# A change to a kernel

A Trainium2 kernel in raw Bass for eight cores. Each change is traced through the code before it is run; then its result is given, and at the end why.

## The inputs

From the reference program:

~~~python
D_MODEL = 1024
BATCH = 1
SEQ = 2048
DEPTH = 1
N_MIXERS = 3
D_FF = 4 * D_MODEL
RMS_EPS = 1e-6
NEG_INF = -1e30
NUM_BUCKETS = 32
REL_MAX_DISTANCE = 2048
DA_HEAD_DIM = 64
DA_HEADS = D_MODEL // (2 * DA_HEAD_DIM)
DA_Q_BLOCK = 128
LRU_WIDTH = D_MODEL
LRU_BLOCK_WIDTH = 256
LRU_BLOCKS = LRU_WIDTH // LRU_BLOCK_WIDTH
CONV_WIDTH = 4
LRU_C = 8.0
DIL_HEAD_DIM = 64
DIL_HEADS = D_MODEL // DIL_HEAD_DIM
DIL_PATTERNS = ((128, 1), (512, 4), (2048, 16))
DIL_GROUPS = len(DIL_PATTERNS)
BAND_BLOCK = 128
N_BIAS_COLS = 2 * DA_HEADS
kernel_name = 'hybrid_diffattn_rglru_dilated_adaln'
_drawn_inputs = setup_inputs
def setup_inputs(seed: int = 0) -> dict:
    key = jax.random.key(seed)
    ks = iter(jax.random.split(key, 40))
    n_a = len(range(0, DEPTH, N_MIXERS))
    n_b = len(range(1, DEPTH, N_MIXERS))
    n_c = len(range(2, DEPTH, N_MIXERS))
    D, W = D_MODEL, LRU_WIDTH
    def nrm(shape, scale):
        return jax.random.normal(next(ks), shape, jnp.float32) * scale
    def gain(shape):
        return 1.0 + nrm(shape, 0.05)
    inp = {}
    inp['x'] = nrm((BATCH, SEQ, D), 1.0)
    inp['c'] = nrm((BATCH, D), 1.0)
    inp['rel_bias'] = nrm((NUM_BUCKETS, N_BIAS_COLS), 0.5)
    inp['w_ada'] = nrm((DEPTH, D, 6 * D), 0.5 * D ** -0.5)
    inp['b_ada'] = nrm((DEPTH, 6 * D), 0.02)
    inp['norm_mix'] = gain((DEPTH, D))
    inp['norm_mlp'] = gain((DEPTH, D))
    inp['mlp_w1'] = nrm((DEPTH, D, D_FF), D ** -0.5)
    inp['mlp_w2'] = nrm((DEPTH, D_FF, D), D_FF ** -0.5)
    inp['da_w_qkv'] = nrm((n_a, D, 3 * D), D ** -0.5)
    inp['da_w_o'] = nrm((n_a, D, D), D ** -0.5)
    inp['da_q_gain'] = gain((n_a, DA_HEAD_DIM))
    inp['da_k_gain'] = gain((n_a, DA_HEAD_DIM))
    inp['da_lam_q1'] = nrm((n_a, DA_HEAD_DIM), 0.1)
    inp['da_lam_k1'] = nrm((n_a, DA_HEAD_DIM), 0.1)
    inp['da_lam_q2'] = nrm((n_a, DA_HEAD_DIM), 0.1)
    inp['da_lam_k2'] = nrm((n_a, DA_HEAD_DIM), 0.1)
    inp['da_sub_gain'] = gain((n_a, 2 * DA_HEAD_DIM))
    inp['lru_w_in'] = nrm((n_b, D, 2 * W), D ** -0.5)
    inp['lru_conv_w'] = nrm((n_b, CONV_WIDTH, W), CONV_WIDTH ** -0.5)
    inp['lru_conv_b'] = nrm((n_b, W), 0.02)
    inp['lru_w_x'] = nrm((n_b, LRU_BLOCKS, LRU_BLOCK_WIDTH, LRU_BLOCK_WIDTH), LRU_BLOCK_WIDTH ** -0.5)
    inp['lru_b_x'] = nrm((n_b, W), 0.02)
    inp['lru_w_a'] = nrm((n_b, LRU_BLOCKS, LRU_BLOCK_WIDTH, LRU_BLOCK_WIDTH), LRU_BLOCK_WIDTH ** -0.5)
    inp['lru_b_a'] = nrm((n_b, W), 0.02)
    a_c = jax.random.uniform(next(ks), (n_b, W), jnp.float32, minval=0.9, maxval=0.999)
    a0 = a_c ** (1.0 / LRU_C)
    inp['lru_a_param'] = jnp.log(a0) - jnp.log1p(-a0)
    inp['lru_w_out'] = nrm((n_b, W, D), W ** -0.5)
    inp['dil_w_qkv'] = nrm((n_c, D, DIL_GROUPS * 3 * D), D ** -0.5)
    inp['dil_w_o'] = nrm((n_c, D, D), D ** -0.5)
    inp['dil_q_gain'] = gain((n_c, DIL_HEAD_DIM))
    inp['dil_k_gain'] = gain((n_c, DIL_HEAD_DIM))
    return inp
def setup_inputs(seed=0):
    import zlib
    import numpy as np
    out = dict(_drawn_inputs(seed))
    spreads = {}
    factors = {'norm_mix': 8.0,
     'da_q_gain': 8.0,
     'da_k_gain': 8.0,
     'da_lam_q1': 8.0,
     'da_lam_k1': 28.46,
     'da_lam_q2': 8.0,
     'da_lam_k2': 8.0,
     'da_sub_gain': 4.732,
     'norm_mlp': 3.26}
    for name, (base, spread) in spreads.items():
        noise = np.random.default_rng([zlib.crc32(name.encode()), seed]).standard_normal(out[name].shape)
        drawn = base * np.exp(spread * noise) if base else spread * noise
        out[name] = __import__('jax').numpy.asarray(drawn.astype(out[name].dtype))
    for name, factor in factors.items():
        out[name] = (out[name] * factor).astype(out[name].dtype)
    return out
~~~

## The kernel

This version passes the check below. Parts that the changes do not touch are left out, as marked.

~~~python
import itertools
import math
from contextlib import ExitStack
import concourse.bass as bass
import numpy as np
from concourse import mybir
F32 = mybir.dt.float32
F32R = mybir.dt.float32r
ALU = mybir.AluOpType
ACT = mybir.ActivationFunctionType
CORES = 8
P = 128
D = 1024
S = 2048
F = 4 * D
DB = D // P
HD = 64
HEADS = D // (2 * HD)
BANK = 512
OWN = S // CORES
# ... lines 21 to 24 left out
BUCKETS = 32
REL_MAX = 2048
MASK = 1e30
DIAG = CORES * (P - 1) + S + CORES
# ... lines 29 to 32 left out
FB = FC // P
LAMBDA = 8 * DB + 3
VECTORS = LAMBDA + 4
def f32(ap):
    return ap.bitcast(F32)
# ... lines 38 to 47 left out
class Scratch:
    def __init__(self, nc):
        def dram(name, shape):
            return nc.dram_tensor(name, shape, F32, kind="Internal").ap()
        self.gates = dram("gates", (2, D))
        self.bias_row = dram("bias_row", (2 * HEADS, DIAG))
# ... lines 54 to 56 left out
class Persist:
    def __init__(self, nc, ctx):
        def sb(name, shape, dt=F32):
            return ctx.enter_context(nc.sbuf_tensor(name, shape, dt))
        self.ident = sb("ident", [P, P])
# ... lines 62 to 66 left out
        self.mod = sb("mod", [P, 6 * DB])
        self.affine = sb("affine", [P, 2, DB])
        self.c_silu = sb("c_silu", [P, DB])
        self.neg_lambda = sb("neg_lambda", [P, 1])
        self.columns = sb("columns", [P, VECTORS])
        self.b_ada = self.columns[:, 0:6 * DB]
        self.norm_gain = self.columns[:, 6 * DB:8 * DB].rearrange("p (n b) -> p n b", b=DB)
        self.q_gain, self.k_gain, self.sub_gain = (self.columns[:, n:n + 1] for n in range(8 * DB, LAMBDA))
class Shared:
    def __init__(self, nc, ctx, ahead):
        def sem(name):
            return ctx.enter_context(nc.semaphore(name))
# ... lines 79 to 95 left out
        self.wo_in = [sem(f"wo_in{h}") for h in range(HEADS)]
    def in_turn(self, ctx, *uses):
        tensors = []
        for n, use in enumerate(uses):
            with ExitStack() as earlier:
                of = ctx if n == len(uses) - 1 else earlier
# ... lines 102 to 148 left out
def projection_units():
    units, normed = [], 0
    for chunk, (kind, half) in enumerate((("v", 0), ("k", 0), ("k", 1), ("q", 0), ("q", 1), ("v", 1))):
        tiles = TILES if kind == "q" else S // P
        for t in range(tiles):
            units.append(Unit(len(units), normed, chunk, kind, half * (BANK // P), t, t == 0, t == tiles - 1))
            normed += kind != "v"
    return units
def keep_busy(nc, keep, ps, n):
    for _ in range(n):
        nc.tensor.matmul(ps, keep.ones[:], keep.ident[:], start=True, stop=True)
def project(nc, ins, keep, scr, shared):
    GT = BANK
    GN = GT // P
    GROUPS = S // GT
    HB = DB // 2
# ... lines 165 to 170 stand in the diff
    LJ = LATE_N // P
    PARTS = 4
    RAW = DB // 2
    ROWS = -(-DIAG // BANK)
    MAPS = BANK // HD
    COLUMN = {"k": D, "q": 0, "v": 2 * D}
    PEND = 7
    SPREAD_AFTER = 8
# ... lines 179 to 184 stand in the diff
    HAND_ON = units[-8].n
    TOKENS = S // P
    lasts = [u.n for u in units if u.last]
# ... lines 188 to 190 left out
    LATE_AT |= {n: (1 + k // 2, k % 2 * HB, k % 2 * HB + HB) for k, n in enumerate(halves[:2 * (LATES - 1)])}
    LATE_SUM_AFTER = {n + (2 if n < TOKENS else 1): m for n, (m, start, stop) in LATE_AT.items() if stop == DB}
    LATE_LOAD_AT = {max(n - 2, TOKENS - 3): [] for n in LATE_AT}
    for n, (m, start, stop) in LATE_AT.items():
        if start == 0:
            LATE_LOAD_AT[max(n - 2, TOKENS - 3)].append(m)
# ... lines 197 to 200 left out
    with ExitStack() as ctx:
        def sb(name, shape, dt=F32, of=ctx):
            return of.enter_context(nc.sbuf_tensor(name, shape, dt))
        def pb(name, shape):
            return ctx.enter_context(nc.psum_tensor(name, shape, F32))
        def sem(name):
            return ctx.enter_context(nc.semaphore(name))
        with ExitStack() as first_use:
            sb("h_hi_front", [P, DB, HALF], of=first_use)
            row = sb("row", [2 * HEADS, DIAG], of=first_use)
# ... lines 211 to 219 stand in the diff
        with ExitStack() as second_use:
            whole_low = sb("squares_lo", [P, TILES, DB, HALF], of=second_use)
        with ExitStack() as first_use:
            sb("h_lo_front", [P, DB, HALF], of=first_use)
            ada = sb("ada_early", [P, ADA_BUFS, HB, BANK], of=first_use)
# ... lines 225 to 239 left out
        ps_t = [pb(f"ps_q{i}", [P, BANK]) for i in range(2)]
        ps_b = pb("ps_b", [P, BANK])
        ps_mod = pb("ps_mod", [P, 6 * DB])
        ps_vec = ps[2]
        c_in = sem("c_in")
        rel_in = sem("rel_in")
        small_in = sem("small_in")
        hot_in = sem("hot_in")
        ada_in = [sem(f"ada_in{i}") for i in range(ADA_BUFS)]
# ... lines 249 to 253 left out
        row_out = sem("row_out")
        const_ok = sem("const_ok")
        ident_ok = sem("ident_ok")
# ... lines 257 to 267 stand in the diff
        xsq_ok = sem("xsq_ok")
        xsum_ok = sem("xsum_ok")
        own_ok = sem("own_ok")
# ... lines 271 to 285 left out
        ss_ok = sem("ss_ok")
        sd_ok = sem("sd_ok")
        rs_ok = sem("rs_ok")
# ... lines 289 to 295 stand in the diff
        early_acc = (acc[:].rearrange("p h n -> p (h n)"), kn[:])
        def columns(chunk):
            u = next(u for u in units if u.chunk == chunk)
            return slice(COLUMN[u.kind] + u.head * P, COLUMN[u.kind] + u.head * P + BANK)
# ... lines 300 to 336 left out
                          ).then_inc((x_next_in if g >= 2 else x_in)[half], 16)
        with nc.Block() as block:
            @block.sync
# ... lines 340 to 347 stand in the diff
                def store(u):
                    tokens = slice(u.tile * P, (u.tile + 1) * P)
                    heads = slice(u.head, u.head + BANK // P)
                    if u.kind == "v":
                        sp.wait_ge(whole_ok, u.n + 1)
                        to = scr.v[heads, :, u.tile].rearrange("h p e -> p h e")
                    else:
                        sp.wait_ge(qk_ok, u.of_kind + 1)
                        to = (scr.k if u.kind == "k" else scr.q)[heads, :, tokens].rearrange("h p s -> p h s")
# ... lines 357 to 361 left out
                    sp.dma_start(to, output_of(u).rearrange("p (h e) -> p h e", e=P)).then_inc(done_out[u.n % 2], 16)
                def hand_on():
                    for i in range(2):
                        sp.wait_ge(done_out[i], 16 * (LAST_V // 2))
                    sp.wait_ge(mod_mm, EARLY + LATES)
                    shared.load_q(sp, scr, 0)
                    sp.wait_ge(w_lo_ok, W_CHUNKS * DB)
# ... lines 369 to 375 stand in the diff
                    shared.load_k(sp, scr, 1)
                    for half in range(2):
                        shared.load_v(sp, scr, 0, half)
                    shared.load_bias(sp, scr, 1)
                with nc.allow_non_contiguous_dma(reason="a column of a small vector"):
                    sp.dma_start(ccol[:, 0, :], ins["c"][0].rearrange("(b p) -> p b", p=P)).then_inc(c_in, 16)
                for half in range(2):
# ... lines 383 to 385 left out
                    for d in range(half * RAW, (half + 1) * RAW):
                        sp.dma_start(raw(d), w_v[:, d, columns(0)]).then_inc(w_in[d // 2], 16)
                for half in range(2):
                    load_x(sp, 1, half)
                for n in range(ADA_BUFS, 2 * EARLY):
                    load_ada(n)
                for u in units:
                    if u.n >= 2:
                        store(units[u.n - 2])
                    if u.n == HAND_ON:
                        hand_on()
                        sp.wait_ge(exp_a, 3)
                        for n, first in enumerate((2 * DB, 5 * DB)):
                            sp.dma_start(scr.gates[n].rearrange("(b p) -> b p", p=P), kn[first:first + DB, 0:P]
                                         ).then_inc(shared.gates_out, 16)
                for u in units[-2:]:
# ... lines 402 to 419 stand in the diff
                    if chunk > W_CHUNKS - 3:
                        for d in range(0, DB, 2):
# ... lines 422 to 432 stand in the diff
                        load_x(pool, g, half)
                load_w(1)
                for u in units:
# ... lines 436 to 443 left out
            @block.scalar
            def _(act):
                def load_small():
# ... lines 447 to 464 stand in the diff
                    nc.scalar.copy(row[:, n * BANK:n * BANK + w], ps_t[n % 2][0:2 * HEADS, 0:w]).then_inc(row_ok, 1)
                def scaled_hi(g, d):
                    if d % HB == 0:
# ... lines 468 to 471 left out
                        if g == 0:
                            act.wait_ge(affine_ok, d // HB + 1)
                    nc.scalar.activation(group(h_hi, g, d), x_part(d), ACT.Copy, scale=keep.affine[:, 0, d:d + 1]
                                         ).then_inc(hhi_ok, 1)
                def split(chunk, d):
# ... lines 477 to 479 left out
                    nc.scalar.copy(w_hi[:, d], raw_of(chunk, d)).then_inc(w_hi_ok, 1)
                def held(u):
                    act.wait_ge(unit_mm, u.n + 1)
                    nc.scalar.copy(pend(u), ps[u.n % 4][:]).then_inc(pend_ok, 1)
# ... lines 484 to 487 left out
                def x_deviations(n):
                    act.wait_ge(root_mm, n + 1)
                    at = slice(n * GN, n * GN + GN) if n < GROUPS else slice(TOKENS, TOKENS + TILES)
                    nc.scalar.activation(root[:, at], ps_t[0][:, at], ACT.Sqrt, bias=keep.eps[:], scale=1.0 / D
                                         ).then_inc(xsd_ok, 1)
                def shift_copy(chunk):
# ... lines 494 to 496 left out
                    nc.scalar.copy(shift_b[:], ps_b[:]).then_inc(shift_all, 1)
# ... lines 498 to 500 left out
                def deviations(u):
                    at = u.of_kind % 2
                    act.wait_ge(ss_ok, u.of_kind + 1)
                    nc.scalar.activation(ms[:, at], ms[:, at], ACT.Sqrt, bias=keep.eps[:], scale=1.0 / HD
                                         ).then_inc(sd_ok, 1)
                def gained(u):
                    act.wait_ge(t_mm, u.of_kind + 1)
                    stored(act, u)
                    gain = keep.k_gain if u.kind == "k" else keep.q_gain
# ... lines 510 to 527 stand in the diff
                    for d in range(half * HB, (half + 1) * HB):
                        scaled_hi(0, d)
                        split(0, d)
# ... lines 531 to 545 left out
                    act.wait_ge(xsum_ok, SUMS * 2)
                    for d in range(half * HB, (half + 1) * HB):
                        scaled_hi(2, d)
# ... lines 549 to 555 stand in the diff
                for d in range(DB):
                    if d in (0, 4):
                        for n in range(2):
# ... lines 559 to 563 left out
                for u in units[TOKENS - 1:]:
# ... lines 565 to 580 left out
                    if u.n == LAST_V + 5:
                        act.wait_ge(lam_mm, 1)
                        nc.scalar.activation(lam[:, 2:4], ps_b[:, 0:2], ACT.Exp).then_inc(exp_a, 1)
                        nc.scalar.copy(kn[0:6 * DB, 0:P], ps_t[0][0:6 * DB, 0:P]).then_inc(exp_a, 1)
            @block.vector
            def _(dve):
                def sum_early(m):
                    if m >= 2:
                        dve.wait_ge(mod_mm, m - 1)
                    out = early_acc[m % 2]
                    for b in range(DB):
                        n = 2 * m + b // HB
                        if b % HB == 0:
                            dve.wait_ge(ada_in[n % ADA_BUFS], 16 * (n // ADA_BUFS + 1))
                        c, w = keep.c_silu[:, b:b + 1], ada[:, n % ADA_BUFS, b % HB]
# ... lines 596 to 602 stand in the diff
                    if u.n not in LATE_AT:
                        return
                    m, start, stop = LATE_AT[u.n]
                    out, w = acc[:, m % 2], late[:, m % 2]
                    for b in range(start, stop)[blocks]:
                        c = keep.c_silu[:, b:b + 1]
                        if b == 0:
                            dve.wait_ge(late_in[m % 2], 16 * (m // 2 + 1))
                            dve.wait_ge(mod_mm, EARLY + max(m - 1, 0))
# ... lines 612 to 621 stand in the diff
                    nc.vector.tensor_tensor(keep.mod[:, at], ps_b[:, cols], keep.b_ada[:, at], ALU.add).then_inc(mod_d, 1)
                    dve.wait_ge(mod_d, 2 + half)
                    nc.vector.scalar_tensor_tensor(out=keep.affine[:, 0, cols], in0=keep.mod[:, at], scalar=1.0,
                                                   in1=keep.norm_gain[:, 0, cols], op0=ALU.add, op1=ALU.mult
                                                   ).then_inc(affine_ok, 1)
                def shifts(half):
                    dve.wait_ge(mod_mm, 2 + half + 1)
                    at = slice(half * HB, (half + 1) * HB)
                    nc.vector.tensor_tensor(keep.mod[:, at], ps_mod[:, at], keep.b_ada[:, at], ALU.add).then_inc(mod_d, 1)
                    dve.wait_ge(mod_d, 4 + half)
                def scaled_lo(g, d):
                    dve.wait_ge(hhi_ok, DB * g + d + 1)
                    nc.vector.scalar_tensor_tensor(out=group(h_lo, g, d), in0=x_part(d), scalar=keep.affine[:, 0, d:d + 1],
                                                   in1=f32(group(h_hi, g, d)), op0=ALU.mult, op1=ALU.subtract
                                                   ).then_inc(hlo_ok, 1)
                def x_sums(g):
# ... lines 638 to 641 left out
                    nc.vector.tensor_tensor(low, low, high, ALU.add).then_inc(xsum_ok, 1)
                    dve.wait_ge(xsum_ok, SUMS * g + 1)
                    nc.vector.tensor_tensor(low[:, 0:2], low[:, 0:2], low[:, 2:4], ALU.add).then_inc(xsum_ok, 1)
                    dve.wait_ge(xsum_ok, SUMS * g + 2)
                    nc.vector.tensor_tensor(summed(g), low[:, 0], low[:, 1], ALU.add).then_inc(xsum_ok, 1)
# ... lines 647 to 650 left out
                def split(chunk, d):
                    dve.wait_ge(w_hi_ok, chunk * DB + d + 1)
                    nc.vector.tensor_tensor(w_lo[:, d], raw_of(chunk, d), f32(w_hi[:, d]), ALU.subtract).then_inc(w_lo_ok, 1)
                def shifted(chunk, blocks):
                    out = shifts_of(chunk)
                    for d in blocks:
                        shift = keep.mod[:, d:d + 1]
                        loaded(dve, chunk, d)
                        if d == 0:
                            if chunk == W_CHUNKS - 2:
                                dve.wait_ge(mod_mm, EARLY + LATES)
# ... lines 662 to 673 left out
                def whole(u):
# ... lines 675 to 686 left out
                    src = pend(u) if u.n < PEND else ps[u.n % 4][:]
# ... lines 688 to 690 left out
                def sums(u):
# ... lines 692 to 694 left out
                    nc.vector.tensor_reduce(ms[:, u.of_kind % 2], ps[u.n % 4][:].rearrange("p (g d) -> p g d", d=HD),
                                            mybir.AxisListType.X, ALU.add).then_inc(ss_ok, 1)
# ... lines 697 to 699 left out
                def scaled(u):
                    dve.wait_ge(rs_ok, u.of_kind + 1)
                    maps = lambda a: a.rearrange("p (g d) -> p g d", d=HD)
                    nc.vector.tensor_tensor(maps(kn[:]), maps(kn[:]),
                                            ms[:, u.of_kind % 2].rearrange("p (g b) -> p g b", b=1).to_broadcast([P, MAPS, HD]),
                                            ALU.mult).then_inc(kn_ok, 1)
                def rest_of_modulation():
                    dve.wait_ge(mod_mm, EARLY + LATES)
                    nc.vector.tensor_tensor(keep.mod[:, 2 * DB:], ps_mod[:, 2 * DB:], keep.b_ada[:, 2 * DB:], ALU.add
                                            ).then_inc(mod_d, 1)
                    dve.wait_ge(mod_d, 6)
                    nc.vector.scalar_tensor_tensor(out=keep.affine[:, 1, :], in0=keep.mod[:, 4 * DB:5 * DB], scalar=1.0,
                                                   in1=keep.norm_gain[:, 1, :], op0=ALU.add, op1=ALU.mult)
                    first, second = (keep.columns[0:HD, LAMBDA + n:LAMBDA + 4:2] for n in range(2))
                    nc.vector.tensor_tensor(lam[0:HD, 0:2], first, second, ALU.mult).then_inc(mod_d, 1)
                def lambda_all():
                    dve.wait_ge(exp_a, 2)
                    nc.vector.scalar_tensor_tensor(out=keep.neg_lambda[:], in0=lam[:, 3:4], scalar=-LAMBDA_INIT,
                                                   in1=lam[:, 2:3], op0=ALU.add, op1=ALU.subtract)
                nc.vector.memset(keep.eps[:], EPS)
                nc.vector.memset(keep.one[:], 1.0)
# ... lines 721 to 744 stand in the diff
                sum_early(1)
                affine(1)
                for d in range(HB, DB):
                    scaled_lo(0, d)
                    split(0, d)
# ... lines 750 to 755 stand in the diff
                sum_early(3)
                x_sums(1)
                for d in range(DB):
# ... lines 759 to 765 left out
                for u in units:
# ... lines 767 to 790 left out
                    if normed:
# ... lines 792 to 797 left out
                        sum_late(u, slice(3, HB))
# ... lines 799 to 812 left out
            @block.tensor
            def _(pe):
                def bias_row(n):
# ... lines 816 to 828 stand in the diff
                        to = ps_b if m < 2 else ps_mod
                        at = m % 2 * EJ + j
                        mm = nc.tensor.matmul(to[:, at:at + 1], early_acc[m % 2][:, j * P:(j + 1) * P], keep.one[:],
# ... lines 832 to 838 stand in the diff
                        mm = nc.tensor.matmul(ps_mod[:, at:at + 1], acc[:, m % 2, j * P:(j + 1) * P], keep.one[:],
                                              start=True, stop=True)
                    mm.then_inc(mod_mm, 1)
                def spread_shift(chunk):
# ... lines 843 to 845 left out
                    nc.tensor.matmul(ps_b[:], keep.ones[:], shifts_of(chunk), start=True, stop=True).then_inc(shift_mm, 1)
                def square_sums(g):
# ... lines 848 to 850 left out
                    for k in range(GN):
                        at = g * GN + k
                        mm = nc.tensor.matmul(ps_t[0][:, at:at + 1], summed(g)[:, k * P:(k + 1) * P], keep.one[:],
                                              start=True, stop=True)
                    mm.then_inc(root_mm, 1)
                def own_square_sums():
                    pe.wait_ge(own_ok, GROUPS)
                    pe.wait_ge(xsd_ok, GROUPS)
                    for t in range(TILES):
                        at = TOKENS + t
                        mm = nc.tensor.matmul(ps_t[0][:, at:at + 1], own_sum[:, t], keep.one[:], start=True, stop=True)
                    mm.then_inc(root_mm, 1)
                def gates_and_lambda():
                    pe.wait_ge(mod_d, 6)
                    pe.wait_ge(qk_ok, units[LAST_V - 1].of_kind + 1)
                    nc.tensor.transpose(ps_t[0][0:6 * DB, 0:P], keep.mod[:], keep.ident[:])
                    pe.wait_ge(mod_d, 7)
# ... lines 868 to 870 left out
                def block_of(u, d):
# ... lines 872 to 875 left out
                    for k, (h, w) in enumerate(((h_hi, w_hi), (h_hi, w_lo), (h_lo, w_hi))):
                        mm = nc.tensor.matmul(ps[u.n % 4][:], h[:, half, d, tokens], w[:, d], start=(d == 0 and k == 0),
                                              stop=(d == DB - 1 and k == 2))
                    return mm
                def product(u):
# ... lines 881 to 887 left out
                    for d in range(DB):
# ... lines 889 to 892 left out
                        mm = block_of(u, d)
                        if u.last:
                            mm.then_inc(w_free, 1)
# ... lines 896 to 898 left out
                    else:
                        mm.then_inc(unit_mm, 1)
                def transposes(u):
# ... lines 902 to 906 left out
                    square = (keep.mirror if u.kind == "q" else keep.ident)[:]
                    for k in range(BANK // P):
                        at = slice(k * P, (k + 1) * P)
# ... lines 910 to 925 stand in the diff
                    pe.wait_ge(hlo_ok, d + 1)
                    pe.wait_ge(w_lo_ok, d + 1)
                    for u in units[:4]:
# ... lines 929 to 934 stand in the diff
                        early_columns(SUM_AFTER[u.n])
                    if u.n in ROOTS_AFTER:
                        square_sums(ROOTS_AFTER[u.n])
# ... lines 938 to 954 left out
def attend(nc, ins, keep, scr, shared, ahead, o_all, dens):
# ... lines 956 to 985 left out
        at = (0 if tile else S) + c * BANK
        return slice(at, at + BANK)
    wo_v = ins["da_w_o"][0].rearrange("(h p) n -> h p n", p=P)
    with ExitStack() as ctx:
        def sb(name, shape, dt=F32):
            return ctx.enter_context(nc.sbuf_tensor(name, shape, dt))
        def pb(name, shape):
            return ctx.enter_context(nc.psum_tensor(name, shape, F32))
        def sem(name):
            return ctx.enter_context(nc.semaphore(name))
# ... lines 996 to 1002 left out
        ps_t = [pb(f"ps_t{i}", [P, BANK]) for i in range(2)]
# ... lines 1004 to 1030 left out
        with nc.Block() as block:
            @block.sync
            def _(sp):
# ... lines 1034 to 1042 left out
                def load_wo(half):
                    sp.wait_ge(add_ok, 2 * N * (HEADS - 1 + half))
# ... lines 1045 to 1066 left out
                for n, gate in enumerate((shared.gate1, ahead.gate2)):
                    sp.dma_start(gate[:], scr.gates[n:n + 1].to_broadcast([P, D])).then_inc(shared.gates_in, 16)
            @block.tensor
            def _(pe):
                def scores(n):
# ... lines 1072 to 1078 left out
                    cols = slice(tile * P, (tile + 1) * P)
                    keys = slice(c * BANK, (c + 1) * BANK)
                    for m in range(2):
                        at = slice(m * HD, (m + 1) * HD)
                        mm = nc.tensor.matmul(ps_s[n % 2][:, m], q[at, h % 2, cols], shared.k[h % 2][at, keys],
                                              start=True, stop=True)
                    mm.then_inc(s_mm, 1)
                def transposes(n):
# ... lines 1087 to 1092 left out
                    for k in range(QB):
                        at = start + k * P
                        rows = seen(tile, c * QB + k)
                        mm = nc.tensor.transpose(ps_t[n % 2][:, k * P:k * P + rows],
                                                 sc[0:rows, h % 2, 0, at:at + P], keep.ident[0:rows, 0:rows])
                    mm.then_inc(t_mm, 1)
                def values(n):
# ... lines 1100 to 1107 left out
                    for kb in range(c * QB, (c + 1) * QB):
                        cols = slice(0, OWN - kb * (P // CORES))
                        mm = nc.tensor.matmul(ps_o[h % 2][:, cols], shared.values_of(h)[:, kb], p[:, kb, cols], start=(kb == 0),
                                              stop=(kb == KB - 1))
                    mm.then_inc(pv_mm, 1)
                def mean_square(h):
                    pe.wait_ge(osq_ok, h + 1)
                    for t in range(TILES):
                        mm = nc.tensor.matmul(ps_o[h % 2][:, t:t + 1], o_sq[:, t * P:(t + 1) * P], keep.mean_e[:], start=True,
                                              stop=True)
                    mm.then_inc(var_mm, 1)
# ... lines 1119 to 1140 left out
            def _(act):
# ... lines 1142 to 1148 left out
                def weights(n):
# ... lines 1150 to 1155 left out
                    nc.scalar.copy(p[:, c * QB:(c + 1) * QB, at:at + rows],
                                   ps_t[n % 2][:].rearrange("p (k q) -> p k q", q=P)[:, :, 0:rows]).then_inc(p_ok, 1)
# ... lines 1158 to 1168 left out
                def variance(h):
                    act.wait_ge(var_mm, h + 1)
                    nc.scalar.copy(shared.var[:, h], ps_o[h % 2][:, 0:TILES]).then_inc(var_out, 1)
                def output_weights_hi(h):
                    act.wait_ge(shared.wo_in[h], 16)
                    act.wait_ge(s_mm, N * (HEADS - 1))
                    nc.scalar.copy(shared.wo_part(0, h), shared.wo_raw[0][:, h]).then_inc(wohi_ok, 1)
# ... lines 1176 to 1178 left out
                def normed_hi():
                    act.wait_ge(on_ok, 1)
                    nc.scalar.copy(head_cols(shared.o_hi, 0), head_cols(o_all, 0)).then_inc(ohi_ok, 1)
# ... lines 1182 to 1204 left out
            def _(pool):
                def output_weights_lo(h):
                    pool.wait_ge(wohi_ok, h + 1)
                    nc.gpsimd.tensor_tensor(shared.wo_part(1, h), shared.wo_raw[0][:, h], f32(shared.wo_part(0, h)),
                                            ALU.subtract).then_inc(wolo_ok, 1)
# ... lines 1210 to 1212 left out
            def _(dve):
# ... lines 1214 to 1235 left out
                def weigh_on(n):
# ... lines 1237 to 1239 left out
                    nc.vector.scalar_tensor_tensor(out=coef[:, i, 1:2], in0=dens[:, tile, h:h + 1],
                                                   scalar=keep.neg_lambda[:], in1=coef[:, i, 0:1], op0=ALU.mult,
                                                   op1=ALU.mult).then_inc(coef_ok, 1)
                def combine(n):
# ... lines 1244 to 1248 left out
                    nc.vector.scalar_tensor_tensor(out=a, in0=b, scalar=coef[:, 1 - tile, 1:2], in1=a, op0=ALU.mult,
                                                   op1=ALU.add).then_inc(comb_ok, 1)
                def mean_squares():
                    den = dens[:].rearrange("p t h -> p h t")
                    nc.vector.scalar_tensor_tensor(out=shared.den_sq[:], in0=den, scalar=EPS, in1=den, op0=ALU.mult,
                                                   op1=ALU.mult).then_inc(den_ok, 1)
# ... lines 1255 to 1297 left out
def roots_as_diagonals(nc, keep, shared, g):
    ident = keep.ident[:].rearrange("p (b n) -> p b n", b=1)
# ... lines 1300 to 1302 left out
class Ahead:
    RAWS = 2
    def place(self, nc, ctx, ins):
        def sb(name, shape, dt=F32):
            return ctx.enter_context(nc.sbuf_tensor(name, shape, dt))
        def sem(name):
            return ctx.enter_context(nc.semaphore(name))
# ... lines 1310 to 1326 left out
def mix(nc, keep, o_all, dens, shared, ins, ahead):
    GROUPS = HEADS // GH
    LAST = 5
    HB = DB // 2
    halves = [slice(n * BANK, (n + 1) * BANK) for n in range(D // BANK)]
    with ExitStack() as ctx:
        def sb(name, shape, dt=F32):
            return ctx.enter_context(nc.sbuf_tensor(name, shape, dt))
        def pb(name, shape):
            return ctx.enter_context(nc.psum_tensor(name, shape, F32))
        def sem(name):
            return ctx.enter_context(nc.semaphore(name))
# ... lines 1339 to 1375 left out
        with nc.Block() as block:
# ... lines 1377 to 1514 left out
            def _(pe):
# ... lines 1516 to 1521 left out
                def output(h, t, n):
# ... lines 1523 to 1527 left out
                    for k, (o, w) in enumerate(((o_hi, wo_hi), (o_hi, wo_lo), (o_lo, wo_hi))):
                        mm = nc.tensor.matmul(ps_y[t][:, halves[n]], o[:, h, rows], w[:, halves[n]],
# ... lines 1530 to 1540 left out
                def transposes(t):
                    pe.wait_ge(xn_ok, t + 1)
                    for half in range(2):
                        if t:
                            pe.wait_ge(hf_second if half else hf_first, t)
                        for d in range(half * HB, (half + 1) * HB):
                            mm = nc.tensor.transpose(ps_g[half][:, d % HB * P:(d % HB + 1) * P], xn[:, d * P:(d + 1) * P],
# ... lines 1548 to 1560 left out
def mlp(nc, ahead, out):
# ... lines 1562 to 1565 left out
    with ExitStack() as ctx:
        def sb(name, shape, dt=F32):
            return ctx.enter_context(nc.sbuf_tensor(name, shape, dt))
        def pb(name, shape):
            return ctx.enter_context(nc.psum_tensor(name, shape, F32))
        def sem(name):
            return ctx.enter_context(nc.semaphore(name))
# ... lines 1573 to 1590 left out
        with nc.Block() as block:
# ... lines 1592 to 1666 left out
            def _(pe):
                def hidden(i):
                    pe.wait_ge(w1lo_ok, i + 1)
                    for fb in range(FB):
# ... lines 1671 to 1673 left out
                        cols = slice(fb * P, (fb + 1) * P)
                        for d in range(DB):
                            for k, (w, h) in enumerate(((w1_hi, ahead.h_hi), (w1_hi, ahead.h_lo), (w1_lo, ahead.h_hi))):
                                mm = nc.tensor.matmul(ps_h[n % (2 * FB)][:, 0:OWN], w[i % 2][:, d, cols], h[:, d],
                                                      start=(d == 0 and k == 0), stop=(d == DB - 1 and k == 2))
                        mm.then_inc(h_mm, 1)
                def second(i):
# ... lines 1681 to 1683 left out
                    for t in range(TILES):
                        rows = slice(t * P, (t + 1) * P)
                        for n, at in enumerate(halves):
                            for fb in range(FB):
                                for k, (g, w) in enumerate(((g_hi, w2_hi), (g_hi, w2_lo), (g_lo, w2_hi))):
                                    mm = nc.tensor.matmul(ps_y[t][:, at], g[:, i % 2, fb, rows], w[i % 2][:, fb, at],
# ... lines 1690 to 1701 left out
        keep = Persist(nc, ctx)
# ... lines 1703 to 1716 left out
def build_program(nc, shapes):
    ins = {name: nc.dram_tensor(f"in_{name}", shape, F32, kind="ExternalInput").ap() for name, shape in shapes.items()}
# ... lines 1719 to 1722 left out
def own_tokens(core):
    row = np.arange(OWN)
# ... lines 1725 to 1731 left out
    for core in range(CORES):
# ... lines 1733 to 1741 left out
    for core in range(CORES):
        out[0, own_tokens(core)] = r.results[core]["out"]
    return out
~~~

## The check

Each version is built for the chip and then run in the instruction-level simulator with its race detector on. The run must end, and the outputs must be finite and agree with the reference within bounds. A version can fail by a data race, a semaphore race, a deadlock, NaN or inf, wrong values, a read of memory that it has not written, or a refusal by the build. The simulator fills memory that was never written with NaN and refuses most reads of bytes that still belong to an earlier tile.

## Change 1, to the kernel above

~~~diff
--- before.py
+++ after.py
@@ -165,6 +165,7 @@
     ADA_BUFS = 4
     EARLY_COLUMN = (D, D + BANK, 0, BANK)
     EARLY = len(EARLY_COLUMN)
+    SUMMED = EARLY - 1
     EJ = BANK // P
     LATE_N = 256
     LATES = 4 * D // LATE_N
@@ -179,6 +180,8 @@
     SUM_AFTER = {6: 2, 7: 3}
     ROOTS_AFTER = {5: 0, 7: 1, 10: 2, 13: 3}
     SUMS = 3
+    GAINS = 8 * DB
+    ROWS_FIRST = 3
     units = projection_units()
     W_CHUNKS = units[-1].chunk + 1
     LAST_V = units[-1].n - (S // P - 1)
@@ -211,9 +214,9 @@
             rel = sb("rel", [BUCKETS + 1, 2 * HEADS], of=first_use)
             rel_hi = sb("rel_hi", [BUCKETS + 1, 2 * HEADS], F32R, of=first_use)
             rel_lo = sb("rel_lo", [BUCKETS + 1, 2 * HEADS], F32R, of=first_use)
-            hot_r = sb("hot_r", [BUCKETS + 1, 2, BANK], F32R, of=first_use)
-            hot = sb("hot", [BUCKETS + 1, DIAG], of=first_use)
-            vectors = sb("vectors", [VECTORS, P], of=first_use)
+            hot = sb("hot", [BUCKETS + 1, DIAG], F32R, of=first_use)
+            vectors = sb("vectors", [GAINS, P], of=first_use)
+            gains = sb("gains", [VECTORS - GAINS, P], of=first_use)
         with ExitStack() as second_use:
             whole_h = sb("pend", [P, TILES, DB, HALF], of=second_use)
         h_hi = sb("h_hi", [P, TILES, DB, HALF], F32R)
@@ -257,11 +260,14 @@
         exp_a = sem("exp_a")
         first_d = sem("first_d")
         lam_mm = sem("lam_mm")
-        hot_ok = sem("hot_ok")
         row_mm = sem("row_mm")
         row_ok = sem("row_ok")
         vec_mm = sem("vec_mm")
+        gains_in = sem("gains_in")
+        gains_mm = sem("gains_mm")
+        gains_ok = sem("gains_ok")
         acc_ok = sem("acc_ok")
+        half_mm = sem("half_mm")
         mod_mm = sem("mod_mm")
         mod_d = sem("mod_d")
         affine_ok = sem("affine_ok")
@@ -289,7 +295,8 @@
         kn_ok = sem("kn_ok")
         t_mm = sem("t_mm")
         qk_ok = sem("qk_ok")
-        SMALL = 4 + 2 * 6
+        SMALL = 3
+        GAIN_LOADS = 1 + 2 * 6
         ada_v = ins["w_ada"][0].rearrange("(b p) n -> p b n", p=P)
         x_v = ins["x_t"].rearrange("(b p) s -> p b s", p=P)
         w_v = ins["da_w_qkv"][0].rearrange("(b p) n -> p b n", p=P)
@@ -340,8 +347,12 @@
             def _(sp):
                 def load_ada(n):
                     m, half = divmod(n, 2)
-                    if n >= ADA_BUFS:
-                        sp.wait_ge(acc_ok, DB * ((n - ADA_BUFS) // 2) + HB * (half + 1))
+                    if n == ADA_BUFS:
+                        sp.wait_ge(half_mm, 1)
+                    elif n == ADA_BUFS + 1:
+                        sp.wait_ge(mod_mm, 1)
+                    elif n > ADA_BUFS:
+                        sp.wait_ge(acc_ok, HB * (half + 1))
                     at = slice(EARLY_COLUMN[m], EARLY_COLUMN[m] + BANK)
                     sp.dma_start(ada[:, n % ADA_BUFS], ada_v[:, half * HB:(half + 1) * HB, at]
                                  ).then_inc(ada_in[n % ADA_BUFS], 16)
@@ -369,7 +380,7 @@
                     sp.wait_ge(shift_ok, W_CHUNKS * DB)
                     shared.load_k(sp, scr, 0)
                     sp.wait_ge(row_out, 16)
-                    sp.wait_ge(acc_ok, (EARLY + LATES) * DB)
+                    sp.wait_ge(acc_ok, (SUMMED + LATES) * DB)
                     shared.load_bias(sp, scr, 0)
                     shared.load_q(sp, scr, 1)
                     sp.wait_ge(unit_mm, HAND_ON)
@@ -402,18 +413,27 @@
                     store(u)
             @block.gpsimd
             def _(pool):
+                def load_gains():
+                    loads = [(gains[2:3], ins["da_sub_gain"])]
+                    pairs = ("da_q_gain", "da_k_gain", None, "da_lam_q1", "da_lam_k1", "da_lam_q2", "da_lam_k2")
+                    for n, name in enumerate(pairs):
+                        for half in range(2 if name else 0):
+                            loads.append((gains[n:n + 1, half * HD:half * HD + HD], ins[name]))
+                    assert len(loads) == GAIN_LOADS
+                    for to, src in loads:
+                        pool.dma_start(to, src).then_inc(gains_in, 16)
                 def load_late(m):
                     if m < 2:
                         pool.wait_ge(hlo_ok, DB * GROUPS)
                         pool.wait_ge(xsum_ok, SUMS * GROUPS)
                     else:
-                        pool.wait_ge(acc_ok, DB * (EARLY + m - 1))
+                        pool.wait_ge(acc_ok, DB * (SUMMED + m - 1))
                     at = slice(2 * D + m * LATE_N, 2 * D + (m + 1) * LATE_N)
                     pool.dma_start(late[:, m % 2], ada_v[:, :, at]).then_inc(late_in[m % 2], 16)
                 def load_w(chunk):
                     before = chunk - 2 if chunk == W_CHUNKS - 1 else chunk - 1
                     if chunk == W_CHUNKS - 2:
-                        pool.wait_ge(acc_ok, DB * (EARLY + LATES))
+                        pool.wait_ge(acc_ok, DB * (SUMMED + LATES))
                     else:
                         pool.wait_ge(w_lo_ok, (before + 1) * DB)
                         pool.wait_ge(shift_ok, (before + 1) * DB)
@@ -422,11 +442,13 @@
                             pool.wait_ge(w_next_in[d // 2], 32 * (chunk - 1))
                     for d in range(DB):
                         pool.dma_start(raw_of(chunk, d), w_v[:, d, columns(chunk)]).then_inc(w_next_in[d // 2], 16)
+                pool.dma_start(hot[:], ins["buckets"].bitcast(F32R)).then_inc(hot_in, 16)
                 for n, (square, base, step) in enumerate(((keep.ident, 0, -1), (keep.mirror, 1 - P, 1))):
                     nc.gpsimd.memset(square[:], 0.0).then_inc(ident_ok, 1)
                     pool.wait_ge(ident_ok, 2 * n + 1)
                     nc.gpsimd.affine_select(out=square[:], in_=square[:], compare_op=ALU.not_equal, fill=1.0,
                                             base=base, pattern=[[step, P]], channel_multiplier=1).then_inc(ident_ok, 1)
+                load_gains()
                 pool.wait_ge(ada_in[ADA_BUFS - 1], 16 * 2)
                 for g in range(2, GROUPS):
                     for half in range(2):
@@ -447,18 +469,10 @@
                     row = lambda a: a.rearrange("(b p) -> b p", p=P)
                     loads = [(vectors[0:6 * DB], row(ins["b_ada"][0])),
                              (vectors[6 * DB:7 * DB], row(ins["norm_mix"][0])),
-                             (vectors[7 * DB:8 * DB], row(ins["norm_mlp"][0])),
-                             (vectors[8 * DB + 2:8 * DB + 3], ins["da_sub_gain"])]
-                    pairs = ("da_q_gain", "da_k_gain", None, "da_lam_q1", "da_lam_k1", "da_lam_q2", "da_lam_k2")
-                    for n, name in enumerate(pairs):
-                        for half in range(2 if name else 0):
-                            loads.append((vectors[8 * DB + n:8 * DB + n + 1, half * HD:half * HD + HD], ins[name]))
+                             (vectors[7 * DB:8 * DB], row(ins["norm_mlp"][0]))]
                     assert len(loads) == SMALL
                     for to, src in loads:
                         act.dma_start(to, src).then_inc(small_in, 16)
-                def round_hot(n):
-                    w = min(BANK, DIAG - n * BANK)
-                    nc.scalar.copy(hot_r[:, n % 2, 0:w], hot[:, n * BANK:n * BANK + w]).then_inc(hot_ok, 1)
                 def bias_row(n):
                     w = min(BANK, DIAG - n * BANK)
                     act.wait_ge(row_mm, n + 1)
@@ -510,18 +524,12 @@
                     nc.scalar.activation(done[:, u.n % 2], ps_t[u.of_kind % 2][:], ACT.Copy, scale=gain[:]
                                          ).then_inc(qk_ok, 1)
                 act.dma_start(rel[0:BUCKETS, :], ins["rel_bias"]).then_inc(rel_in, 16)
-                act.dma_start(hot[:], ins["buckets"]).then_inc(hot_in, 16)
+                load_small()
                 act.wait_ge(const_ok, 1)
                 act.wait_ge(c_in, 16)
                 nc.scalar.activation(ccol[:, 1, :], ccol[:, 0, :], ACT.Exp, scale=-1.0).then_inc(exp_a, 1)
-                load_small()
-                act.wait_ge(hot_in, 16)
-                for n in range(2):
-                    round_hot(n)
                 for n in range(ROWS):
                     bias_row(n)
-                    if n + 2 < ROWS:
-                        round_hot(n + 2)
                 act.wait_ge(row_ok, ROWS)
                 act.dma_start(scr.bias_row, row[:]).then_inc(row_out, 16)
                 for half in range(2):
@@ -549,7 +557,7 @@
                 held(units[PEND - 1])
                 x_deviations(1)
                 for half in range(2):
-                    act.wait_ge(acc_ok, DB * EARLY)
+                    act.wait_ge(acc_ok, DB * SUMMED)
                     x_squares(2, half)
                 shift_copy(0)
                 x_deviations(2)
@@ -596,7 +604,7 @@
                         if b == 0:
                             a = nc.vector.tensor_scalar(out, w, c, None, ALU.mult)
                         else:
-                            dve.wait_ge(acc_ok, m * DB + b)
+                            dve.wait_ge(acc_ok, (m - 1) * DB + b)
                             a = nc.vector.scalar_tensor_tensor(out=out, in0=w, scalar=c, in1=out, op0=ALU.mult, op1=ALU.add)
                         a.then_inc(acc_ok, 1)
                 def sum_late(u, blocks):
@@ -612,10 +620,22 @@
                             dve.wait_ge(root_mm, GROUPS)
                             a = nc.vector.tensor_scalar(out, w[:, b], c, None, ALU.mult)
                         else:
-                            dve.wait_ge(acc_ok, (EARLY + m) * DB + b)
+                            dve.wait_ge(acc_ok, (SUMMED + m) * DB + b)
                             a = nc.vector.scalar_tensor_tensor(out=out, in0=w[:, b], scalar=c, in1=out, op0=ALU.mult,
                                                                op1=ALU.add)
                         a.then_inc(acc_ok, 1)
+                def first_affine():
+                    dve.wait_ge(half_mm, 1)
+                    at, cols = slice(DB, DB + HB), slice(0, HB)
+                    nc.vector.tensor_tensor(keep.mod[:, at], ps_b[:, cols], keep.b_ada[:, at], ALU.add).then_inc(first_d, 1)
+                    dve.wait_ge(first_d, 7)
+                    dve.wait_ge(mod_mm, 1)
+                    nc.vector.tensor_tensor(keep.mod[:, at], keep.mod[:, at], ps_b[:, D // P:D // P + HB], ALU.add
+                                            ).then_inc(mod_d, 1)
+                    dve.wait_ge(mod_d, 2)
+                    nc.vector.scalar_tensor_tensor(out=keep.affine[:, 0, cols], in0=keep.mod[:, at], scalar=1.0,
+                                                   in1=keep.norm_gain[:, 0, cols], op0=ALU.add, op1=ALU.mult
+                                                   ).then_inc(affine_ok, 1)
                 def affine(half):
                     dve.wait_ge(mod_mm, half + 1)
                     at, cols = slice(DB + half * HB, DB + (half + 1) * HB), slice(half * HB, (half + 1) * HB)
@@ -721,24 +741,22 @@
                 nc.vector.memset(keep.mean_e[:], 1.0 / P)
                 nc.vector.memset(keep.ones[:], 1.0)
                 nc.vector.memset(rel[BUCKETS:BUCKETS + 1, :], MASK).then_inc(const_ok, 1)
+                dve.wait_ge(rel_in, 16)
+                nc.vector.tensor_scalar(rel[0:BUCKETS, :], rel[0:BUCKETS, :], -1.0, None, ALU.mult).then_inc(first_d, 1)
+                dve.wait_ge(first_d, 1)
+                nc.vector.tensor_copy(rel_hi[:], rel[:]).then_inc(first_d, 1)
+                dve.wait_ge(first_d, 2)
+                nc.vector.tensor_tensor(rel_lo[:], rel[:], f32(rel_hi[:]), ALU.subtract).then_inc(first_d, 1)
                 dve.wait_ge(exp_a, 1)
                 nc.vector.tensor_scalar(ccol[:, 1, :], ccol[:, 1, :], 1.0, None, ALU.add).then_inc(first_d, 1)
-                dve.wait_ge(first_d, 1)
+                dve.wait_ge(first_d, 4)
                 nc.vector.reciprocal(ccol[:, 1, :], ccol[:, 1, :]).then_inc(first_d, 1)
-                dve.wait_ge(first_d, 2)
+                dve.wait_ge(first_d, 5)
                 nc.vector.tensor_tensor(keep.c_silu[:], ccol[:, 0, :], ccol[:, 1, :], ALU.mult).then_inc(first_d, 1)
-                dve.wait_ge(rel_in, 16)
-                nc.vector.tensor_scalar(rel[0:BUCKETS, :], rel[0:BUCKETS, :], -1.0, None, ALU.mult).then_inc(first_d, 1)
-                dve.wait_ge(first_d, 4)
-                nc.vector.tensor_copy(rel_hi[:], rel[:]).then_inc(first_d, 1)
-                dve.wait_ge(first_d, 5)
-                nc.vector.tensor_tensor(rel_lo[:], rel[:], f32(rel_hi[:]), ALU.subtract).then_inc(first_d, 1)
-                dve.wait_ge(first_d, 3)
-                sum_early(0)
                 dve.wait_ge(vec_mm, 1)
-                nc.vector.tensor_copy(keep.columns[:], ps_vec[:, 0:VECTORS]).then_inc(mod_d, 1)
+                nc.vector.tensor_copy(keep.columns[:, 0:GAINS], ps_vec[:, 0:GAINS]).then_inc(mod_d, 1)
                 dve.wait_ge(mod_d, 1)
-                affine(0)
+                first_affine()
                 for d in range(HB):
                     scaled_lo(0, d)
                     split(0, d)
@@ -750,6 +768,10 @@
                 x_sums(0)
                 for d in range(DB):
                     scaled_lo(1, d)
+                dve.wait_ge(gains_mm, 1)
+                nc.vector.tensor_copy(keep.columns[:, GAINS:VECTORS], ps_mod[:, 6 * DB - (VECTORS - GAINS):6 * DB]
+                                      ).then_inc(gains_ok, 1)
+                dve.wait_ge(gains_ok, 1)
                 nc.vector.tensor_scalar(keep.q_gain[:], keep.q_gain[:], -(HD ** -0.5), None, ALU.mult)
                 nc.vector.tensor_scalar(keep.sub_gain[:], keep.sub_gain[:], 1.0 - LAMBDA_INIT, None, ALU.mult)
                 sum_early(2)
@@ -816,13 +838,22 @@
                     w = min(BANK, DIAG - n * BANK)
                     if n >= 2:
                         pe.wait_ge(row_ok, n - 1)
-                    pe.wait_ge(hot_ok, n + 1)
+                    pe.wait_ge(hot_in, 16)
                     for part, r in enumerate((rel_hi, rel_lo)):
-                        mm = nc.tensor.matmul(ps_t[n % 2][0:2 * HEADS, 0:w], r[:], hot_r[:, n % 2, 0:w],
+                        mm = nc.tensor.matmul(ps_t[n % 2][0:2 * HEADS, 0:w], r[:], hot[:, n * BANK:n * BANK + w],
                                               start=(part == 0), stop=(part == 1))
                     mm.then_inc(row_mm, 1)
+                def first_columns(half):
+                    pe.wait_ge(ada_in[half], 16)
+                    for j in range(EJ):
+                        at = half * (D // P) + j
+                        for b in range(HB):
+                            mm = nc.tensor.matmul(ps_b[:, at:at + 1], ada[:, half, b, j * P:(j + 1) * P],
+                                                  keep.c_silu[:, half * HB + b:half * HB + b + 1], start=(b == 0),
+                                                  stop=(b == HB - 1))
+                    mm.then_inc(mod_mm if half else half_mm, 1)
                 def early_columns(m):
-                    pe.wait_ge(acc_ok, (m + 1) * DB)
+                    pe.wait_ge(acc_ok, m * DB)
                     if m % 2:
                         pe.wait_ge(mod_d, m + 1)
                     for j in range(EJ):
@@ -832,7 +863,7 @@
                                               start=True, stop=True)
                     mm.then_inc(mod_mm, 1)
                 def late_columns(m):
-                    pe.wait_ge(acc_ok, (EARLY + m + 1) * DB)
+                    pe.wait_ge(acc_ok, (SUMMED + m + 1) * DB)
                     pe.wait_ge(mod_d, 5)
                     for j in range(LJ):
                         at = 2 * DB + m * LJ + j
@@ -910,16 +941,20 @@
                         mm = nc.tensor.transpose(ps_t[u.of_kind % 2][:, at], kn[:, at], square)
                     mm.then_inc(t_mm, 1)
                 pe.wait_ge(const_ok, 1)
+                pe.wait_ge(first_d, 3)
+                for n in range(ROWS_FIRST):
+                    bias_row(n)
                 pe.wait_ge(first_d, 6)
-                for n in range(ROWS):
+                first_columns(0)
+                for n in range(ROWS_FIRST, ROWS):
                     bias_row(n)
                 pe.wait_ge(ident_ok, 4)
                 pe.wait_ge(small_in, 16 * SMALL)
-                nc.tensor.transpose(ps_vec[:, 0:VECTORS], vectors[:], keep.ident[0:VECTORS, 0:VECTORS]).then_inc(vec_mm, 1)
-                early_columns(0)
-                pe.wait_ge(mod_d, 1)
+                nc.tensor.transpose(ps_vec[:, 0:GAINS], vectors[:], keep.ident[0:GAINS, 0:GAINS]).then_inc(vec_mm, 1)
+                first_columns(1)
                 pe.wait_ge(row_ok, ROWS)
                 keep_busy(nc, keep, ps_t[0][:, 0:P], 8)
+                pe.wait_ge(mod_d, 1)
                 for d in range(DB):
                     if d == HB - 1:
                         early_columns(1)
@@ -929,6 +964,10 @@
                         mm = block_of(u, d)
                         if d == DB - 1:
                             mm.then_inc(unit_mm, 1)
+                pe.wait_ge(gains_in, 16 * GAIN_LOADS)
+                at = slice(6 * DB - (VECTORS - GAINS), 6 * DB)
+                nc.tensor.transpose(ps_mod[:, at], gains[:], keep.ident[0:VECTORS - GAINS, 0:VECTORS - GAINS]
+                                    ).then_inc(gains_mm, 1)
                 for u in units[4:]:
                     product(u)
                     if u.n in SUM_AFTER:
~~~

### Trace

1. Hunks in order.
- `SUMMED` = 3, `GAINS` = 64, `ROWS_FIRST` = 3.
- `hot` becomes F32R and `hot_r` goes. `vectors` shrinks to 64 rows and `gains` [7, P] is new.
- `hot_ok` goes. `gains_in`, `gains_mm`, `gains_ok` and `half_mm` are new. `SMALL` = 3, `GAIN_LOADS` = 13.
- `load_ada` has new waits. Counts of `acc_ok` move from EARLY to SUMMED in SP, Pool, ACT, DVE and PE.
- The `hot` and `gains` loads move to Pool, and `round_hot` goes.
- `first_affine` replaces `affine(0)`. It reads `ps_b` columns 0:4 and 8:12.
- The `rel` work comes before the silu work on `first_d`.
- PE gets `first_columns` and splits the bias rows. A gains transpose goes into `ps_mod` 41:48.

2. Is the `hot` load legal? `ins["buckets"].bitcast(F32R)` goes into an F32R tile. The Trainium skill's DMA page says that a float32r destination always casts, and that a cast needs the GpSimd queue. The line is `pool.dma_start(hot[:], ...)`, the right queue. PE waits `hot_in` 16 before the matmul. The ACT rounding is gone together with its `hot_ok` wait. Closed.

3. Are the gains rows all written? Row 2 takes `da_sub_gain`. Rows 0, 1, 3, 4, 5, 6 each take two 64-wide halves: 1 + 12 = 13 loads, equal to `GAIN_LOADS`. VECTORS = 64 + 3 + 4 = 71, so `gains` has 7 rows. The transpose fills `ps_mod` columns 48 - 7 = 41 to 47, and DVE copies 41:48 into columns 64:71. The first printed users of those columns are the q_gain and sub_gain scalings, after `gains_ok` 1.

4. Does `ps_mod` suffer from the borrowed columns? The next PE write there is `early_columns(2)`, after unit 6, with `pe.wait_ge(acc_ok, 16)`. DVE adds the last of those 16 in `sum_early(2)`, which follows `dve.wait_ge(gains_ok, 1)`. The copy is therefore finished. `late_columns` comes later still, behind at least 32 of `acc_ok`. No clash.

5. `first_d` by hand: rel negate 1, rel_hi 2, rel_lo 3, add 4, reciprocal 5, c_silu 6. PE waits 3 before the bias rows and 6 before `first_columns(0)`. `first_affine` makes it 7 and waits 7. The values agree.

6. Can the start deadlock? PE `bias_row(2)` needs `row_ok` 1. ACT gives it after `const_ok`, `c_in` and its Exp, none of which need a later PE step. DVE waits `exp_a` 1 after rel_lo. Rows 3 to 5 need `row_ok` 2 to 4, from ACT rows 0 to 2 and on. DIAG = 8·127 + 2048 + 8 = 3072, so ROWS = 6. Nothing is circular.

7. The `ada` slots. n = 4 refills slot 0 behind `half_mm` 1, when `first_columns(0)` has read it. n = 5 refills slot 1 behind `mod_mm` 1, when `first_columns(1)` has read it. n = 6 waits `acc_ok` 4 and n = 7 waits 8, which are the first four and all eight blocks of `sum_early(1)`. `sum_early(1)` waits `(m - 1) * DB + b` = 1 to 7. `early_columns` m = 1, 2, 3 wait 8, 16, 24. The last late sum gives (3 + 16)·8 = 152, matching the SP wait `(SUMMED + LATES) * DB`. These counts hold.

8. Arithmetic of `first_columns`. Each column j has four matmuls, start at b = 0 and stop at b = 3, finished before the next column starts. A later start clears the bank's bits but not data, and no group is open across it. Half 0 goes to `ps_b` 0:4 and half 1 to 8:12; their sum plus b_ada is the full product. The operands are 128 × 128 stationary and one moving column. The values would be right.

9. `ps_vec` is `ps[2]`. The block product of unit 2 writes it only after `pe.wait_ge(mod_d, 1)`, which the copy of 64 columns gives. The wait moved below `keep_busy`, which touches `ps_t[0]` only, behind `row_ok` ROWS. Closed.

10. Do `gains` bytes survive until the late transpose? They lie in a first_use area that `pend` and `h_hi` reuse. The printed ACT line before group 2 waits `xsum_ok` SUMS * 2, given by `x_sums(1)`, which DVE runs after `gains_mm`. That orders the group 2 writes. The position of `pend(u)` for units 0 to 3 is in left-out lines, so that overlap stays undecided.

11. Is `ps_b` shared between PE and DVE at one time? DVE issues, in order: wait `vec_mm` 1, copy of columns, wait `mod_d` 1, then in `first_affine` `dve.wait_ge(half_mm, 1)` and a tensor_tensor that reads `ps_b[:, cols]` with cols 0:4. PE issues: `first_columns(0)` giving `half_mm`, bias rows 3 to 5, the transpose giving `vec_mm`, then `first_columns(1)`, whose only wait is `ada_in[1]` 16. It writes `ps_b` columns 8 to 11 with 16 matmuls on all partitions.

12. What orders those two? `mod_mm` 1, the end of `first_columns(1)`, is waited on by DVE only after the first read: `dve.wait_ge(first_d, 7)`, then `dve.wait_ge(mod_mm, 1)`. In the other direction PE waits neither `first_d` 7 nor `mod_d` before `first_columns(1)`. After `vec_mm` both run free: DVE does one small copy and then reads, while PE is in its 16 matmuls if slot 1 has landed. The columns are disjoint, but `ps_b` is [P, 512] fp32, exactly one 2 KiB bank. The Trainium skill's PSUM page says that a TensorE write and a VectorE read of one bank and quadrant together raise PSUM_COLLISION even at disjoint columns, and that nothing arbitrates.

13. Does some older guard cover it? `early_columns(1)` has `pe.wait_ge(mod_d, 2)`, which keeps PE out of columns 4:8 until DVE's `ps_b` reads are done. That is the same hazard at disjoint columns, guarded. The removed sequence had `affine(0)` wait `mod_mm` 1 with no PE write to `ps_b` until `mod_d` 2. `first_columns(1)` has no such wait. The second read, of 8:12, is behind `mod_mm` 1 and safe.

14. Weighing: counts, values, space and slots hold, and no deadlock appears. The unordered pair on the bank of `ps_b` is the fault: PE writes of `first_columns(1)` against the first read in `first_affine`. It arises early, before any output. The unseen place of `pend` would give the same class. The forecast is a data race by PSUM bank conflict, with some doubt over how strictly disjoint columns of a bank are reported.

Verdict before the run: it fails with a data race (chance of passing: 17 in 100).

### Result

The version failed with a data race.

~~~text
PsumBankConflict: PSUM bank conflict (core 0): DVE READ(ps_b) and the earlier PE WRITE(ps_b) both use PSUM bank 6, partitions 0-31, and nothing orders them: the earlier instruction is PE instruction #39 and engine DVE is only synchronized with PE instructions through #29.
Prior Instruction I-2202 :  PE Matmult out=[dt.float32@ps_b_set+10:[[512, 128], [1, 1]]] in=[dt.float32@c_silu_set+5:[[8, 128], [1, 1]], dt.float32@ada_early_set+2816:[[8192, 128], [1, 128]]] start_tensor_calc=False stop_tensor_calc=False tile_size=(128, 128) tile_position=(0, 0) 
Current Instruction I-911 : DVE TensorTensor wait:S[half_mm]>=1 out=[dt.float32@mod_set+8:[[48, 128], [1, 4]]] in=[dt.float32@ps_b_set:[[512, 128], [1, 4]], dt.float32@columns_set+8:[[71, 128], [1, 4]]] op=AluOpType.add  update:S[first_d]++1
~~~

## Trying a fix

Steps 11 to 13 found this fault. PE instruction #39 writes ps_b column 10, the b = 1 matmul of j = 2 in first_columns(1); DVE's I-911 reads columns 0:4 in bank 6 and is synchronized only through #29, the transpose behind vec_mm. PE must wait for that read, first_d 7.

~~~diff
--- before.py
+++ after.py
@@ -952,4 +952,5 @@
                 pe.wait_ge(small_in, 16 * SMALL)
                 nc.tensor.transpose(ps_vec[:, 0:GAINS], vectors[:], keep.ident[0:GAINS, 0:GAINS]).then_inc(vec_mm, 1)
+                pe.wait_ge(first_d, 7)
                 first_columns(1)
                 pe.wait_ge(row_ok, ROWS)
~~~

The seventh count of first_d comes from the DVE read itself, so all 16 writes of first_columns(1) follow it. DVE needs only half_mm, vec_mm and its own mod_d 1 for that count, and PE has issued the work behind the first two already, so no cycle forms. The second read stays behind mod_mm 1, and early_columns(1) behind mod_d 2. What remains is the late gains transpose, whose bytes pend may reuse in left-out lines. Chance of passing: 77 in 100.

The patched version failed with a data race.

~~~text
RaceCondition: Single-core race (core 0)
WRITE(pend) without proper synchronization with prior op READ(gains) which is PE instruction #154, but this WRITE is only synchronized with PE instructions through #153.
Prior Instruction I-2339 :  PE Matmult wait:S[gains_in]>=208 out=[dt.float32@ps_mod_set+41:[[48, 128], [1, 7]]] in=[dt.float32@ident_set:[[128, 7], [1, 7]], dt.float32@gains_set:[[128, 7], [1, 128]]] start_tensor_calc=True stop_tensor_calc=True is_transpose=True tile_size=(32, 128) tile_position=(0, 0)  update:S[gains_mm]++1
Current Instruction I-445 : ACT Activation out=[dt.float32@pend_set+12288:[[16384, 128], [1024, 4], [1, 512]]] in=[dt.float32@xg_set+2048:[[4096, 128], [1, 2048]], 0, 1, 0] func=ActivationFunctionType.Square  update:S[xsq_ok]++1
~~~

### A second try, on top of the first

The first fault is gone; another one that it hid now shows, the overlap that step 10 left undecided. PE instruction #154, the gains transpose, reads gains; ACT's Square I-445 writes pend from element 12288, in blocks of 512 spaced 1024. With printed sizes, gains likely starts near 8192 + 3072 + 48 + 3072 + 128 = 14512, inside the third block. The write knows PE only through #153. From #29, 16 column matmuls, 8 of keep_busy, 4 of early_columns(1) and 96 block matmuls make 153: the unit_mm increment of unit 3. The change put the transpose one instruction after it. The transpose has to precede that increment. The ACT line sits in left-out code, so moving the PE lines is surest: ahead of the last block, every unit_mm count covers them.

~~~diff
--- before.py
+++ after.py
@@ -960,4 +960,9 @@
                     if d == HB - 1:
                         early_columns(1)
+                    elif d == DB - 1:
+                        pe.wait_ge(gains_in, 16 * GAIN_LOADS)
+                        at = slice(6 * DB - (VECTORS - GAINS), 6 * DB)
+                        nc.tensor.transpose(ps_mod[:, at], gains[:], keep.ident[0:VECTORS - GAINS, 0:VECTORS - GAINS]
+                                            ).then_inc(gains_mm, 1)
                     pe.wait_ge(hlo_ok, d + 1)
                     pe.wait_ge(w_lo_ok, d + 1)
@@ -966,8 +971,4 @@
                         if d == DB - 1:
                             mm.then_inc(unit_mm, 1)
-                pe.wait_ge(gains_in, 16 * GAIN_LOADS)
-                at = slice(6 * DB - (VECTORS - GAINS), 6 * DB)
-                nc.tensor.transpose(ps_mod[:, at], gains[:], keep.ident[0:VECTORS - GAINS, 0:VECTORS - GAINS]
-                                    ).then_inc(gains_mm, 1)
                 for u in units[4:]:
                     product(u)
~~~

All four unit_mm increments of the first units now follow the gains read, so a write ordered after unit 3 is ordered after it. The transpose uses ps_mod, not the banks of the open groups. Its gains_in wait needs only Pool loads that follow the ident work, so no cycle is added, and DVE still copies behind gains_mm. A later writer tied to neither count, or another hidden overlap in left-out lines, remains possible. Chance of passing: 84 in 100.

The patched version passed the check.

The run passed: the transpose ahead of the last block orders the `gains` read before the Square write, and the first try's `first_d` wait holds. That the write is tied to PE by `unit_mm`, and where `gains` lies, were guesses at left-out lines. The patched version was not run on a chip. Both patches cure. PE gives up running `first_columns(1)` beside DVE's first read, and meets its `gains_in` wait one block earlier. A separate bank for one half would keep that overlap.

## Why change 1 failed

The rule that decides the first fault is in the message and in the Trainium skill's PSUM page: two engines need ordering per bank and quadrant, not per address. Before the change `affine(0)` read `ps_b` after `mod_mm` 1, and PE wrote there again behind `mod_d` 2.

A chip would be harmed if the two overlap: the page reports PSUM_COLLISION and wrong read data (not run).

The second fault is in SBUF. Tensors of a `first_use` area share bytes with what is placed there next, so the last read of the old tensor must come before an event that the new writer waits for. A count raised before that read does not cover it, even when the read is the next instruction on the same engine. Before the change the gain rows were part of `vectors`, and their one transpose came ahead of the unit products and so ahead of all of `unit_mm`. The separate late transpose lost that cover.

The trace in hindsight. Steps 11 and 12 decided the first fault, and step 13 found the contrasting guard. One slip is in step 6: "Rows 3 to 5 need `row_ok` 2 to 4, from ACT rows 0 to 2 and on". Those counts come from ACT rows 1 to 3, and the no-deadlock finding stands.

Step 14's doubt about disjoint columns is settled: the checker reports them.

Step 10 rightly left the overlap of `gains` with `pend` undecided, and the second run showed it to be real. It looked at `pend(u)` and at the group 2 writes behind `xsum_ok`, while the writer was a Square of x into the same area, which that wait did not cover. Step 14 expected "the same class" from `pend`. It is a data race too, but on SBUF bytes and not on a PSUM bank. In the patched version the transpose precedes the `unit_mm` increments of units 0 to 3.

To carry over. When work on one PSUM bank and quadrant is split into two halves with separate semaphores, check that a read of the first half is ordered against the PE writes of the second, even where the columns are disjoint. When a read of reused bytes is moved later, check that it still precedes the count on which the next writer relies.
